# A change to a kernel

A Trainium2 kernel in raw Bass. Each change is traced through the code before it is run; then its result is given, and at the end why.

## The inputs

From the reference program:

~~~python
D_MODEL = 2048
BATCH = 1
SEQ = 256
DEPTH = 1
CHUNK = 64
N_META = 16
HEAD_DIM = 128
SB_HEADS = 8
FOX_HEADS = 8
SB_WIDTH = SB_HEADS * HEAD_DIM
FOX_WIDTH = FOX_HEADS * HEAD_DIM
MIX_WIDTH = SB_WIDTH + FOX_WIDTH
C_IN = 3 * SB_WIDTH + 4 * FOX_WIDTH + FOX_HEADS
Q_BLOCK = 128
PEER_HEADS = 8
PEER_TOPK = 16
N_KEYS = 128
N_EXPERTS = N_KEYS * N_KEYS
D_KEY = 256
PEER_BLOCK = 128
EPS = 1e-6
N_ATTN_HEADS = 8
ATTN_WIDTH = N_ATTN_HEADS * HEAD_DIM
MOBA_BLOCK = 256
MOBA_TOPK = 3
Q_CHUNK = 32
ROPE_THETA = 10000.0
SSM_WIDTH = D_MODEL // 2
SSM_GROUP = 16
SSM_GROUPS = SSM_WIDTH // SSM_GROUP
SSM_STATE = 64
FFN_HIDDEN = 5632
CONV_WIDTH = 3
N_BRANCHES = 2
N_MOD = 6
IN_WIDTH = 3 * ATTN_WIDTH + SSM_WIDTH + N_BRANCHES * D_MODEL
NEG_INF = -1e30
_drawn_inputs = setup_inputs
def setup_inputs(seed=0):
    out = dict(first_inputs(seed))
    for name, value in second_inputs(seed + 1).items():
        if name != "x":
            out[name + "_2"] = value
    return out
def setup_inputs(seed=0):
    import zlib
    import numpy as np
    out = dict(_drawn_inputs(seed))
    spreads = {}
    factors = {'fox_q_gain': 4.75,
     'fox_k_gain': 5.353,
     'sb_out_gain': 2.991,
     'fox_out_gain': 4.491,
     'norm_ffn': 2.714,
     'b_mod_2': 7.94,
     'norm1_g_2': 8.0,
     'q_norm_g_2': 8.0,
     'k_norm_g_2': 8.0,
     'ssm_lambda_re_2': 64.0,
     'ssm_lambda_im_2': 64.0,
     'ssm_log_dt_2': 64.0,
     'ssm_b_re_2': 64.0,
     'ssm_b_im_2': 64.0,
     'ssm_c_re_2': 64.0,
     'ssm_c_im_2': 64.0,
     'w_glu_2': 3.336,
     'b_glu_2': 196.793,
     'norm2_g_2': 8.0,
     'conv_b_2': 33.473}
    for name, (base, spread) in spreads.items():
        noise = np.random.default_rng([zlib.crc32(name.encode()), seed]).standard_normal(out[name].shape)
        drawn = base * np.exp(spread * noise) if base else spread * noise
        out[name] = __import__('jax').numpy.asarray(drawn.astype(out[name].dtype))
    for name, factor in factors.items():
        out[name] = (out[name] * factor).astype(out[name].dtype)
    return out
~~~

## The kernel

This version passes the check below. Parts that the changes do not touch are left out, as marked.

~~~python
from contextlib import ExitStack, contextmanager
import numpy as np
import concourse.bass as bass
from concourse import mybir
F32 = mybir.dt.float32
F32R = mybir.dt.float32r
I32 = mybir.dt.int32
U32 = mybir.dt.uint32
ALU = mybir.AluOpType
ACT = mybir.ActivationFunctionType
AX = mybir.AxisListType
P = 128
SEQ = 256
META = 16
KEYS = META + SEQ
D = 2048
KC = D // P
HEADS = 8
RING = 4
HALF = 1024
PAIRS = 2
SCALE = float(P) ** -0.5
EPS = 1e-6
TOPK = 16
N_SUB = 128
SLOTS = HEADS * TOPK
# ... lines 27 to 34 stand in the diff
INV_2PI = 0.15915494309189535
TWO_PI_PARTS = (6.28125, 2029 / 2.0**20, 2 * np.pi - 6.28125 - 2029 / 2.0**20)
PI_BELOW = 3.1415925
STREAM = [("w_in", 112), ("w_out", 32), ("w_query", 32), ("peer_u", 256), ("peer_v", 256), ("w_in_2", 128),
          ("w_glu", 8), ("w_attn_br", 16), ("w_ssm_br", 16), ("w_out_2", 32), ("w_up", 176), ("w_down", 88)]
FIRST = {}
_n = 0
for _name, _halves in STREAM:
    FIRST[_name] = _n
# ... lines 44 to 46 left out
class Steps:
    def __init__(self, eng, sem):
        self.eng, self.sem, self.done, self.turn = eng, sem, 0, 0
    def link(self, ins):
        ins.then_inc(self.sem, 1)
        self.done += 1
        self.eng.wait_ge(self.sem, self.turn + self.done)
    @contextmanager
    def loop(self, turns, links):
        with self.eng.Fori(0, turns) as i:
            before, self.turn = self.done, i * links
            yield i
            assert self.done - before == links, (self.done - before, links)
            self.turn = 0
# ... lines 61 to 63 left out
def build(nc, d, out, last_stage=99):
    ctx = ExitStack()
    with ctx:
        def sb(name, shape, dt=F32):
            return ctx.enter_context(nc.sbuf_tensor(name, shape, dt))
        def sem(name):
            return ctx.enter_context(nc.semaphore(name))
        at = -(-nc.sbuf_base // 32) * 32
        arena = sb("arena", [P, 2 * KC * KEYS])
# ... lines 73 to 85 left out
        mod = sb("mod", [P, N_MOD * KC])
        gmod = sb("gmod", [P, KC])
        rstd = sb("rstd", [P, 2, KEYS])
        small = sb("small", [P, 44])
# ... lines 90 to 99 left out
        def region(start, *shape):
            n = 1
            for s in shape:
                n *= s
            assert start + n <= 128 * SEQ
            v = big[:, start:start + n]
            if len(shape) == 1:
                return v
            names = "abcd"[:len(shape)]
            return v.rearrange(f"p ({' '.join(names)}) -> p {' '.join(names)}",
                               **{k: s for k, s in zip(names, shape)})
# ... lines 111 to 121 left out
        modring = region(B1, MOD_RING, D)
        modacc = region(B1 + 32 * KEYS, MOD_FIRST, D)
# ... lines 124 to 138 left out
        a1 = [attention_parts(big, B1), attention_parts(arena, 0)]
        sums_of = [small[:, 0:8], small[:, 36:44]]
# ... lines 141 to 147 left out
        cand = region(T0 + 512, 256)
        oneh = region(T0 + 768, 16, 16)
        sel = region(T0 + 1024, 3, 2, SLOTS)
        sel8 = region(T0 + 1024, 3, 2 * HEADS, TOPK)
        best = region(T0 + 1024 + 768, 16)
        hTf = arena
        oneA = hTf[:, 0:2048].rearrange("p (g t i) -> p g t i", g=4, t=4)
# ... lines 155 to 168 stand in the diff
        cst = region(B2 + 768, 2, 2, 4, 32)
        cc = region(B2 + 1280, 3, 4, 32)
        ct = region(B2 + 1664, 2, 4, 32)
        ysum = region(B2 + 1920, SEQ)
        wide_tile = lambda v: v.rearrange("p (a b) -> p a b", a=4)
        s5_p, s5_q, s5_zr, s5_zi, s5_ta, s5_tb = (region(B2 + 2176 + 1024 * k, 4, SEQ) for k in range(6))
        s5_cos = [region(B2 + 2176 + 1024 * k, 4, SEQ) for k in (6, 7)]
        s5_ang, s5_num = (wide_tile(arena[:, 1024 * k:1024 * (k + 1)]) for k in (0, 1))
        s5_sin = [wide_tile(arena[:, 1024 * k:1024 * (k + 1)]) for k in (2, 3)]
        s5_out = [wide_tile(arena[:, 1024 * k:1024 * (k + 1)]) for k in (4, 5, 6, 7)]
        glug = region(B2, 8, SEQ)
        mtmp = region(B2 + 2048, 2, SEQ)
        h2b = region(B2 + 2560, KC, SEQ)
        sqb = region(B2 + 6656, KC, SEQ)
        act = region(0, FC, SEQ)
        cva = region(B2, SEQ)
        cgt = region(B2 + 256, SEQ)
        keysx = region((TAIL - 8) * SEQ, D)
# ... lines 187 to 195 left out
        x_in = sem("x_in")
        pool_steps = sem("pool_steps")
        consts_ready = sem("consts_ready")
        dve_steps = sem("dve_steps")
        act_steps = sem("act_steps")
        squares = sem("squares")
        sums = sem("sums")
# ... lines 203 to 208 stand in the diff
        flog = sem("flog")
        flog_in = sem("flog_in")
        flog_abs = sem("flog_abs")
        flog_ln = sem("flog_ln")
        decay_ready = sem("decay_ready")
        head_sq = sem("head_sq")
        head_sum = sem("head_sum")
# ... lines 216 to 219 left out
        sb_staged, sb_z, sb_soft, sb_v, sb_log, sb_after, sb_logw, sb_expw, sb_w, sb_out = (
            sem("sb_" + n) for n in "staged z soft v log after logw expw w out".split())
        sb_free, fa_free, ma_free = (sem(n + "_free") for n in ("sb", "fa", "ma"))
        fa_staged, fa_scores, fa_v, fa_max, fa_exp, fa_p, fa_pt, fa_ptc, fa_out = (
            sem("fa_" + n) for n in "staged scores v max exp p pt ptc out".split())
        ma_staged, ma_scores, ma_v, ma_max, ma_exp, ma_p, ma_pt, ma_ptc, ma_out = (
            sem("ma_" + n) for n in "staged scores v max exp p pt ptc out".split())
        msq, msum, mvar, mrstd, merged_ready = (sem("m_" + n) for n in "sq sum var rstd ready".split())
        x1_ready = sem("x1_ready")
        keys_in = sem("keys_in")
        sx_done = sem("sx_done")
        sx_copied = sem("sx_copied")
        best_ready, best_exp, picks_done, picks_turned, picks_ready = (
            sem("pk_" + n) for n in "best exp done turned ready".split())
        hots, weighted, gates_done, gates_used = (sem("g_" + n) for n in "hots weighted done used".split())
        experts_done = sem("experts_done")
        x2_ready = sem("x2_ready")
# ... lines 237 to 242 stand in the diff
        gated = sem("gated")
        m_done = sem("m_done")
        x3_ready = sem("x3_ready")
        up_pre, up_silu, act_ready = (sem("up_" + n) for n in "pre silu ready".split())
        y_ready = sem("y_ready")
        y_out = sem("y_out")
        block = ctx.enter_context(nc.Block())
        stage = lambda n: n <= last_stage
        @block.sync
        def _(sp):
# ... lines 253 to 255 left out
            done_at = {"w_in": 1, "w_out": 4, "w_query": 5, "peer_u": 6, "peer_v": 7, "w_in_2": 8, "w_glu": 11,
                       "w_attn_br": 11, "w_ssm_br": 11, "w_out_2": 11, "w_up": 12, "w_down": 12}
            for name, halves in STREAM:
                cutoff = not stage(done_at[name])
                with sp.Fori(0, 1 if cutoff else halves // RING) as g:
                    for s in range(RING):
                        sp.wait_ge(lo_ready, g * (2 * RING) + 2 * (FIRST[name] + s + 1))
# ... lines 263 to 270 left out
        def _(pool):
# ... lines 272 to 290 left out
            if stage(1):
                with pool.Fori(0, MOD_FIRST) as part:
                    for kc in range(KC):
                        pool.wait_ge(modw_used, part * KC + kc + 1)
                        pool.dma_start(modring[:, kc % MOD_RING, :],
                                       d["w_mod"][part * KC + kc]).then_inc(modw_in[kc % MOD_RING], 16)
# ... lines 297 to 302 left out
            if stage(7):
                with pool.Fori(0, SEQ // 16) as g:
                    for b in range(4):
                        pool.wait_ge(hots, g * 8 + b * 2 + 2)
                        pool.tensor_tensor(oneA[:, b, :, :], oneA[:, b, :, :],
                                           picked[:, 2, bass.ds(g * 16 + b * 4, 4)].unsqueeze(2).to_broadcast([P, 4, P]),
                                           ALU.mult).then_inc(weighted, 1)
            if stage(8):
# ... lines 311 to 326 stand in the diff
                pe.wait_ge(sem_in, value)
                for c in range(n):
                    last = pe.matmul(PS[:, bank, at:at + width], ones[:, :], of[:, c, :], start=c == 0, stop=c == n - 1)
                last.then_inc(sem_out, 1)
            def three(out, hi, lo, rhi, rlo, start, stop, **more):
                pe.matmul(out, hi, rhi, start=start, stop=False, **more)
                pe.matmul(out, hi, rlo, start=False, stop=False, **more)
                return pe.matmul(out, lo, rhi, start=False, stop=stop, **more)
            def dense(name, chunk0, width, turns=None):
                h0_ = FIRST[name]
                o = KEYS - width
                n = dict(STREAM)[name] // 8
                with pe.Fori(*(turns or (0, n))) as g:
                    for c in range(4):
                        pe.wait_ge(banks_free, g * 4 + (chunk0 + c + 1))
                        for half in range(2):
                            for kc in range(8):
                                if kc % 4 == 0:
                                    pe.wait_ge(lo_ready, g * 16 + 2 * (RING + h0_ + 2 * c + half) + kc // 4 + 1)
                                at_ = slice(kc * P, (kc + 1) * P)
                                last = three(PS[:, c, 0:width], whi[:, half, at_], wlo[:, half, at_],
                                             hhi[:, half * 8 + kc, o:], hlo[:, half * 8 + kc, o:],
                                             half == 0 and kc == 0, half == 1 and kc == 7)
                                if kc % 4 == 3:
                                    last.then_inc(quarters_used, 1)
            def dense_half(name, chunk0, base):
                h0_ = FIRST[name]
                with pe.Fori(0, dict(STREAM)[name] // 8) as g:
                    for c in range(8):
                        pe.wait_ge(banks_free, g * 8 + (chunk0 + c + 1))
                        for kc in range(8):
                            if kc % 4 == 0:
                                pe.wait_ge(lo_ready, g * 16 + 2 * (RING + h0_ + c) + kc // 4 + 1)
                            at_ = slice(kc * P, (kc + 1) * P)
                            last = three(PS[:, c % 4, 0:SEQ], whi[:, c % 2, at_], wlo[:, c % 2, at_],
                                         hhi[:, base + kc, META:], hlo[:, base + kc, META:], kc == 0, kc == 7)
                            if kc % 4 == 3:
                                last.then_inc(quarters_used, 1)
            def spread(name, turns, first, staged):
                h0_ = FIRST[name]
# ... lines 367 to 380 left out
                if first:
                    body(0, True)
                with pe.Fori(1 if first else 0, turns) as g:
                    body(g, False)
            def softmax_heads(a, keys, kbase, src, staged, scores, v_ready, p_ready, pt, ptc, done, decays):
                nk = -(-keys // P)
                width = [min(P, keys - P * j) for j in range(nk)]
                with pe.Fori(0, HEADS // 2) as g:
                    for b in range(2):
                        h, B = g * 2 + b, 3 * b
                        pe.wait_ge(staged, g * 4 + (b * 2 + 2))
                        pe.wait_ge(fa_free if decays else ma_free, g * 2 + (b + 1))
# ... lines 393 to 419 left out
            def sum_mod(acc, first, parts):
                for n in range(parts * KC):
                    last = pe.matmul(PS[:, 6, first * KC + n:first * KC + n + 1], acc[:, n * P:(n + 1) * P], ones[:, 0:1],
# ... lines 423 to 425 left out
            if stage(1):
                sum_features(sq0, KC, 7, KEYS, 0, squares, 1, sums)
                pe.wait_ge(in_f32, 4)
                for kc in range(KC):
                    last = pe.matmul(PS[0:HEADS, 5, 0:KEYS], wf[:, kc, :], h0[:, kc, :], start=kc == 0, stop=kc == KC - 1)
# ... lines 431 to 433 left out
            if stage(2):
# ... lines 435 to 440 left out
                pe.wait_ge(modw_used, MOD_FIRST * KC + MOD_RING)
                sum_mod(modacc.rearrange("p a b -> p (a b)"), 0, MOD_FIRST)
                with pe.Fori(0, HEADS // 2) as g:
                    for b in range(2):
                        pe.wait_ge(sb_staged, g * 6 + (b * 3 + 3))
                        pe.wait_ge(sb_free, g * 2 + (b + 1))
# ... lines 447 to 471 left out
            if stage(4):
                for part in range(2):
                    pe.wait_ge(msq, 2)
                    for c in range(8):
                        last = pe.matmul(PS[:, 7, part * SEQ:(part + 1) * SEQ], ones[:, :],
                                         sq1[:, part * 8 + c, 0:SEQ], start=c == 0, stop=c == 7)
# ... lines 478 to 501 left out
            if stage(7):
                with pe.Fori(0, SEQ // 16) as g:
# ... lines 504 to 508 left out
                                             start=True, stop=True)
                        last.then_inc(gates_done, 1)
                pe.wait_ge(gates_used, 4 + SEQ // 4)
                spread("peer_v", N_SUB // 4, True, 0)
            if stage(8):
                pe.wait_ge(experts_done, 1)
                sum_features(sqb, KC, 7, SEQ, 0, squares, 3, sums)
# ... lines 516 to 527 stand in the diff
                with pe.Fori(0, 8) as g:
                    for b in range(2):
                        pe.wait_ge(rot_done, g * 2 + b + 1)
                        pe.matmul(PS[:, b, 0:SEQ], swap[:, :], p2[:, g * 2 + b, :], start=True, stop=True).then_inc(swapped, 1)
                softmax_heads(a2, SEQ, 8, p2, ma_staged, ma_scores, ma_v, ma_p, ma_pt, ma_ptc, ma_out, False)
            if stage(10):
                def project(g, c):
                    pe.wait_ge(bc_in[c % 2], (g + c // 2) * 32 + 32)
                    pe.wait_ge(s5_u, g * 2 + (c + 1))
                    for q in range(4):
                        for part in range(2):
                            last = pe.matmul(PS[:, q, part * SEQ:(part + 1) * SEQ],
                                             bst[32 * q:32 * q + 32, c % 2, part, :], ust[32 * q:32 * q + 32, :],
                                             start=True, stop=True)
                    last.then_inc(s5_bu, 1)
# ... lines 543 to 548 stand in the diff
                    last.then_inc(s5_y, 1)
                project(0, 0)
                with pe.Fori(0, 3) as g:
                    for b in range(2):
                        project(g, b + 1)
                        read_out(g, b)
                project(3, 1)
# ... lines 556 to 567 left out
            if stage(12):
# ... lines 569 to 571 left out
                pe.wait_ge(act_ready, FC + 1)
                spread("w_down", FC // 4, True, N_SUB)
        @block.scalar
        def _(sc):
            s = Steps(sc, act_steps)
            f = sc.activation
            def split(g, first, n):
                for k in range(2):
                    m = first + n + k
                    sc.wait_ge(raw_in[m % RING], g * 32 + 16 * (m // RING + 1))
                    for q in range(2):
                        sc.wait_ge(quarters_used, g * 16 + (2 * m + q + 1))
                        f(whi[:, m % PAIRS, quarter(q)], raw[:, m % RING, quarter(q)], ACT.Copy).then_inc(hi_ready, 1)
            def copy_out(name, chunk0, tiles, at, dst, func, width):
                with sc.Fori(0, tiles // 4) as g:
                    for k in range(4):
                        split(g, FIRST[name] + 2 * at, 2 * k + 2)
                        sc.wait_ge(quarters_used, g * 16 + 2 * (PAIRS + FIRST[name] + 2 * (at + k + 1)))
                        f(dst(g * 4 + (at + k)), PS[:, k, 0:width], func).then_inc(banks_free, 1)
            def split_only(name, tiles):
                with sc.Fori(0, tiles // 4) as g:
                    for k in range(4):
                        split(g, FIRST[name], 2 * k + 2)
# ... lines 595 to 599 left out
            def spread_in(name, turns, of, staged, last):
                def body(g, end):
                    for k in range(4):
                        if not (end and k == 3):
                            sc.wait_ge(quarters_used, g * 16 + 2 * (PAIRS + FIRST[name] + 2 * k))
                            f(hhi[:, (k + 1) % 2, META:], of(g * 4 + (k + 1)), ACT.Copy).then_inc(stage_hi, 1)
                        if not (end and last and k == 3):
                            split(g, FIRST[name], 2 * k + 2)
                f(hhi[:, 0, META:], of(0), ACT.Copy).then_inc(stage_hi, 1)
                with sc.Fori(0, turns - 1) as g:
# ... lines 610 to 614 left out
            def softmax_heads(a, keys, scores, v_ready, mx, ex, pt, ptc):
                nk = -(-keys // P)
                with sc.Fori(0, HEADS // 2) as g:
# ... lines 618 to 637 left out
            if stage(1):
                f(small[:, 8:24], vecs[:, V_C:V_C + KC], ACT.Silu).then_inc(c_ready, 1)
# ... lines 640 to 648 left out
            if stage(2):
                sc.wait_ge(banks_free, 4 + 56)
                sc.wait_ge(modw_used, MOD_FIRST * KC + MOD_RING)
# ... lines 652 to 694 left out
            if stage(6):
                def gelus(g, start, k):
                    split(g, FIRST["peer_u"] + 2 * start, 2 * k + 2)
                    sc.wait_ge(quarters_used, g * 16 + 2 * (PAIRS + FIRST["peer_u"] + 2 * (start + k + 1)))
                    f(ga[:, g * 4 + (start + k), :], PS[:, k, 0:SEQ], ACT.Gelu).then_inc(banks_free, 1)
                def gelu_out(start, turns):
                    with sc.Fori(0, turns) as g:
                        for k in range(4):
                            gelus(g, start, k)
                with sc.Fori(0, 16) as u:
# ... lines 705 to 707 left out
                    f(best, best, ACT.Exp, bias=small[:, 6:7], accum_out=small[:, 7:8]).then_inc(best_exp, 1)
# ... lines 709 to 713 left out
            if stage(7):
                sc.wait_ge(gates_used, 4 + SEQ // 4)
                spread_in("peer_v", N_SUB // 4, lambda j: ga[:, j, :], 0, last_stage == 7)
                sc.wait_ge(quarters_used, 2 * (PAIRS + FIRST["w_in_2"]))
                sc.dma_start(x2[:, :, :], d["x1"]).then_inc(x1_back, 16)
            if stage(8):
                sc.wait_ge(experts_done, 1)
                sc.wait_ge(x2_ready, 1)
                sc.dma_start(convw, d["convw"]).then_inc(lam_in, 16)
                sc.dma_start(posi, d["pos"]).then_inc(lam_in, 16)
                sc.dma_start(lamp[:, 0:3, :], d["lam"]).then_inc(lam_in, 16)
                f(sqb[:, :, :], x2[:, :, :], ACT.Square).then_inc(squares, 1)
                root(3)
                split_input(SPLITS["h2"], h2b, 0, 4, META)
# ... lines 728 to 734 stand in the diff
            if stage(9):
                sc.wait_ge(ang_ready, 1)
                s.link(f(sinr, angr, ACT.Sin))
                s.link(f(cosr, angr, ACT.Sin, scale=0.5))
                f(cosr, cosr, ACT.Square).then_inc(sin_ready, 1)
                softmax_heads(a2, SEQ, ma_scores, ma_v, ma_max, ma_exp, ma_pt, ma_ptc)
            if stage(10):
# ... lines 742 to 745 left out
                f(sq2[:, 12, 0:32], lamp[:, 4, :], ACT.Sin).then_inc(lam_c, 1)
                f(sq2[:, 13, 0:32], lamp[:, 4, :], ACT.Sin, scale=0.5).then_inc(lam_c, 1)
                sc.wait_ge(s5_lam, 1)
                def angles(g, c):
                    for q in range(4):
                        f(s5_num[:, q, :], ramp[:, :], ACT.Copy, scale=lamp[:, 2, bass.ds(g * 8 + (c * 4 + q), 1)])
                    for q in range(4):
                        last = f(s5_ang[:, q, :], ramp[:, :], ACT.Copy,
# ... lines 754 to 759 stand in the diff
                    f(s5_cos[c % 2], s5_cos[c % 2], ACT.Copy, scale=-2.0, bias=1.0).then_inc(s5_sinr, 1)
                def gelu(g, c):
                    sc.wait_ge(s5_ys, g * 2 + (c + 1))
                    f(p2[:, g * 2 + (c + 24), :], ysum, ACT.Gelu_apprx_tanh).then_inc(s5_gel, 1)
                angles(0, 0)
                angles(0, 1)
                with s.loop(3, 6) as g:
# ... lines 767 to 771 left out
            if stage(11):
                split_input(SPLITS["h3"], p2[:, 24:32, :], 0, 8, META)
                split_input(SPLITS["ys0"], p2[:, 0:8, :], 8, 8, META)
                for k in range(8):
                    if k % 2 == 0:
                        split(0, FIRST["w_glu"], k + 2)
                    sc.wait_ge(quarters_used, 2 * (PAIRS + FIRST["w_glu"] + k + 1))
# ... lines 779 to 785 left out
            if stage(12):
# ... lines 787 to 790 left out
                with sc.Fori(0, 22) as g:
                    for k in range(4):
                        split(g, FIRST["w_up"], 2 * k + 2)
                        sc.wait_ge(quarters_used, g * 16 + 2 * (PAIRS + FIRST["w_up"] + 2 * (k + 1)))
                        sc.wait_ge(act_ready, g * 2 + k // 2 + 1)
# ... lines 796 to 800 left out
                sc.wait_ge(act_ready, FC + 1)
                spread_in("w_down", FC // 4, lambda j: act[:, j, :], N_SUB, True)
        @block.vector
        def _(dv):
# ... lines 805 to 808 left out
            def hold():
                dv.memset(small[:, 30:31], 0.0)
            def split(g, first, n):
                for k in range(2):
                    m = first + n + k
                    for q in range(2):
                        dv.wait_ge(hi_ready, g * 16 + (2 * m + q + 1))
                        dv.tensor_tensor(wlo[:, m % PAIRS, quarter(q)], raw[:, m % RING, quarter(q)],
                                         whi[:, m % PAIRS, quarter(q)], ALU.subtract).then_inc(lo_ready, 1)
            def split_only(name, tiles):
                with dv.Fori(0, tiles // 4) as g:
                    for k in range(4):
                        split(g, FIRST[name], 2 * k + 2)
# ... lines 822 to 827 left out
            def spread_in(name, turns, of, staged, last):
                def body(g, end):
                    for k in range(4):
# ... lines 831 to 834 left out
                        if not (end and last and k == 3):
                            split(g, FIRST[name], 2 * k + 2)
                dv.wait_ge(stage_hi, staged + 1)
                dv.tensor_tensor(hlo[:, 0, META:], of(0), hhi[:, 0, META:], ALU.subtract).then_inc(stage_lo, 1)
                with dv.Fori(0, turns - 1) as g:
                    body(g, False)
                body(turns - 1, True)
            def normalise(turn, width, x, h, group0, gain, shift=None):
                o = KEYS - width
                dv.wait_ge(sums, turn)
                link(dv.tensor_scalar(rstd[:, 1, 0:width], PS[:, 7, 0:width], 1.0 / D, EPS, ALU.mult, ALU.add))
                dv.reciprocal(rstd[:, 0, 0:width], rstd[:, 1, 0:width]).then_inc(var_ready, 1)
                if turn == 1:
# ... lines 848 to 850 left out
                dv.wait_ge(rstd_ready, turn)
                for c in range(KC):
# ... lines 853 to 857 left out
                    if c % 4 == 3:
                        dv.memset(small[:, 26:27], 0.0).then_inc(in_f32, 1)
                        dv.wait_ge(in_f32, group0 + c // 4 + 1)
                split_input(group0, h, 0, 4, o)
            def head_norms(turn, sq, rs, src, base, width, gains):
                for n in range(16):
                    dv.wait_ge(head_sum, turn * 16 + n + 1)
                    dv.tensor_scalar(rs[:, n, :], PS[:, n % 4, 0:width], 1.0 / P, EPS, ALU.mult, ALU.add).then_inc(head_var, 1)
                dv.wait_ge(head_var, turn * 17 + 16)
                dv.reciprocal(rs[:, :, :], rs[:, :, :]).then_inc(head_var, 1)
                dv.wait_ge(head_rstd, turn + 1)
# ... lines 869 to 873 left out
                dv.wait_ge(qk_ready, turn * 2 + 2)
# ... lines 875 to 896 left out
                link(dv.tensor_scalar(num, num, ROUND, -ROUND, ALU.add, ALU.add))
                for c in TWO_PI_PARTS:
                    link(dv.scalar_tensor_tensor(ang, num, -float(c), ang, ALU.mult, ALU.add))
                return dv.tensor_scalar(ang, ang, PI_BELOW, -PI_BELOW, ALU.min, ALU.max)
            link(dv.memset(ones[:, :], 1.0))
            link(dv.memset(rstd[:, :, :], 1.0))
            dv.memset(small[:, 26:27], 0.0).then_inc(lo_ready, 2 * RING)
# ... lines 904 to 910 stand in the diff
            dv.wait_ge(vecs_in, 32)
            dv.wait_ge(x_in, 16)
            vec = lambda c: vecs[:, c:c + 1]
            if stage(1):
# ... lines 915 to 934 stand in the diff
                dv.wait_ge(mod_summed, 1)
                n = MOD_FIRST * KC
                link(dv.tensor_tensor(mod[:, 0:n], PS[:, 6, 0:n], vecs[:, V_BMOD:V_BMOD + n], ALU.add))
                dv.tensor_scalar(logf, PS[0:HEADS, 5, 0:KEYS], vecs[0:HEADS, V_BF:V_BF + 1], None, ALU.add).then_inc(flog_in, 1)
                dv.wait_ge(flog_ln, 1)
                link(dv.scalar_tensor_tensor(logf, logf, 0.0, logt, ALU.min, ALU.subtract))
                link(dv.tensor_tensor_scan(sumf, ones[0:HEADS, 0:1].to_broadcast([HEADS, KEYS]), logf, 0.0, ALU.mult, ALU.add))
# ... lines 942 to 948 left out
                with s.loop(HEADS // 2, 6) as g:
# ... lines 950 to 970 left out
                    for b in range(2):
                        dv.wait_ge(sb_out, g * 2 + (b + 1))
                        move(p1[:, g * 2 + b, META:], PS[:, 3 * b + 2, 0:SEQ]).then_inc(sb_free, 1)
                dv.wait_ge(sb_free, HEADS + 2)
            if stage(3):
                softmax_heads(a1, KEYS, p1, 24, 40, META, fa_staged, fa_scores, fa_max, fa_exp, fa_p, fa_out, fa_free)
                dv.memset(small[:, 26:27], 0.0).then_inc(fa_staged, 1)
            if stage(4):
# ... lines 979 to 989 left out
                dv.memset(small[:, 26:27], 0.0).then_inc(in_f32, 4)
                split_input(SPLITS["h"], hm, 0, 4, META)
                dv.wait_ge(x0_again, 16)
                with dv.Fori(0, 4) as g:
                    for k in range(4):
                        split(g, FIRST["w_out"], 2 * k + 2)
                        dv.wait_ge(quarters_used, g * 16 + 2 * (PAIRS + FIRST["w_out"] + 2 * (k + 1)))
# ... lines 997 to 1002 left out
            if stage(6):
                dv.wait_ge(sx_copied, 8)
                v1, v2, vb = (small_t[:, k, :] for k in range(3))
                with s.loop(16, 28) as u:
                    split(u, FIRST["peer_u"], 2)
# ... lines 1008 to 1022 left out
                    split(u, FIRST["peer_u"], 4)
# ... lines 1024 to 1028 left out
                    link(dv.tensor_scalar(small[:, 6:7], vb[:, 0:1], -1.0, None, ALU.mult))
# ... lines 1030 to 1035 left out
                    dv.memset(small[:, 26:27], 0.0).then_inc(best_ready, 1)
                    link(dv.max_index(idx[:, 2, 8:16], vb[:, 8:16], st2))
                    split(u, FIRST["peer_u"], 6)
# ... lines 1039 to 1048 left out
                    link(dv.reciprocal(small[:, 27:28], small[:, 7:8]))
                    link(dv.tensor_scalar(small_t[:, 9, :], best, small[:, 27:28], None, ALU.mult))
                    split(u, FIRST["peer_u"], 8)
                    for c in range(3):
                        move(sel8[:, c, u, :], small_t[:, 7 + c, :]).then_inc(picks_done, 1)
                with dv.Fori(16, TAIL // 4) as g:
                    for k in range(4):
                        split(g, FIRST["peer_u"], 2 * k + 2)
# ... lines 1057 to 1060 left out
                with dv.Fori(TAIL // 4, N_SUB // 4) as g:
                    for k in range(4):
                        split(g, FIRST["peer_u"], 2 * k + 2)
            if stage(7):
                dv.wait_ge(picks_ready, 6)
                dv.wait_ge(banks_free, 4 + 216)
                dv.wait_ge(quarters_used, 2 * (PAIRS + FIRST["peer_v"]))
                dv.memset(small[:, 26:27], 0.0).then_inc(gates_used, 4)
                def one_hots(g, b):
                    for side, one in ((1, oneB), (0, oneA)):
                        dv.tensor_tensor(one[:, b % 4, :, :], ramp[:, 0:P].unsqueeze(1).to_broadcast([P, 4, P]),
                                         picked[:, side, bass.ds(g * 16 + b * 4, 4)].unsqueeze(2).to_broadcast([P, 4, P]),
                                         ALU.is_equal).then_inc(hots, 1)
                def apply_gates(g, b):
                    dv.wait_ge(gates_done, g * 4 + b + 1)
                    part = ga[:, :, bass.ds(g * 16 + b * 4, 4)]
                    dv.tensor_tensor(part, part, PS[:, b, :].rearrange("p (t j) -> p j t", t=4),
# ... lines 1078 to 1080 left out
                with dv.Fori(0, SEQ // 16 - 1) as g:
# ... lines 1082 to 1090 left out
                dv.wait_ge(quarters_used, 2 * (PAIRS + FIRST["w_in_2"]))
                dv.wait_ge(x1_back, 16)
                link(dv.tensor_tensor(x2[:, :, :], x2[:, :, :], PS[:, :, :].rearrange("p a (b t) -> p (a b) t", b=2), ALU.add))
                dv.memset(small[:, 26:27], 0.0).then_inc(experts_done, 1)
                dv.memset(small[:, 27:28], 0.0).then_inc(x2_ready, 1)
            if stage(8):
                link(dv.scalar_tensor_tensor(gmod[:, :], mod[:, 16:32], 1.0, vecs[:, V_N1:V_N1 + KC], ALU.add, ALU.mult))
# ... lines 1098 to 1114 stand in the diff
                dv.wait_ge(mod_summed, 2)
                n = MOD_FIRST * KC
                link(dv.tensor_tensor(mod[:, n:], PS[:, 6, n:N_MOD * KC], vecs[:, V_BMOD + n:V_BMOD + N_MOD * KC], ALU.add))
                link(dv.tensor_copy(numr, posi))
                link(dv.tensor_scalar(angr, numr, vec(V_FREQ), None, ALU.mult))
                link(dv.tensor_scalar(numr, angr, INV_2PI, None, ALU.mult))
                reduce_angle(angr, numr).then_inc(ang_ready, 1)
# ... lines 1122 to 1124 left out
                with s.loop(8, 4) as g:
                    for b in range(2):
# ... lines 1127 to 1129 left out
                        dv.tensor_tensor(p2[:, g * 2 + b, :], p2[:, g * 2 + b, :], numr, ALU.add).then_inc(rot_done, 1)
                        dv.wait_ge(rot_done, g * 2 + b + 2)
                softmax_heads(a2, SEQ, p2, 0, 16, 0, ma_staged, ma_scores, ma_max, ma_exp, ma_p, ma_out, ma_free)
            if stage(10):
                lr, li, dt, mag, phi = (lamp[:, k, :] for k in range(5))
                t = [sq2[:, 8 + k, 0:32] for k in range(4)]
                sn, sh = sq2[:, 12, 0:32], sq2[:, 13, 0:32]
# ... lines 1137 to 1161 left out
                dv.memset(small[:, 26:27], 0.0).then_inc(s5_lam, 1)
# ... lines 1163 to 1165 left out
                def output(g, c):
                    dv.wait_ge(s5_y, g * 2 + (c + 1))
                    dv.wait_ge(s5_gel, g * 2 + c + 1)
                    link(dv.scalar_tensor_tensor(ysum, p2[:, g * 2 + (c + 24), :], vecs[:, bass.ds(g * 2 + (c + V_D), 1)],
                                                 PS[:, 4, 0:SEQ], ALU.mult, ALU.add))
                    dv.memset(small[:, 27:28], 0.0).then_inc(s5_ys, 1)
                def chunk(g, c, first=False, last=False):
                    cos, sin = s5_cos[c % 2], s5_sin[c % 2]
# ... lines 1174 to 1179 stand in the diff
                    dv.tensor_tensor(s5_ta, sin, bim, ALU.mult)
                    dv.tensor_tensor(s5_q, cos, bim, ALU.mult)
                    link(dv.tensor_tensor(s5_tb, sin, bre, ALU.mult))
                    if not last:
                        move(ust, p2[:, g * 2 + (c + 25), :]).then_inc(s5_u, 1)
                    dv.tensor_tensor(s5_p, s5_p, s5_ta, ALU.add)
                    link(dv.tensor_tensor(s5_q, s5_q, s5_tb, ALU.subtract))
                    for q in range(4):
                        decay = mag[:, bass.ds(g * 8 + (c * 4 + q), 1)].to_broadcast([P, SEQ])
                        dv.tensor_tensor_scan(s5_zr[:, q, :], decay, s5_p[:, q, :], 0.0, ALU.mult, ALU.add)
                        i = dv.tensor_tensor_scan(s5_zi[:, q, :], decay, s5_q[:, q, :], 0.0, ALU.mult, ALU.add)
# ... lines 1191 to 1196 stand in the diff
                    link(dv.tensor_tensor(ct[:, 0, :, :], ci, wide(cim, g, c), ALU.mult))
                    dv.tensor_tensor(cc[:, 2, :, :], ct[:, 0, :, :], cc[:, 0, :, :], ALU.subtract)
                    link(dv.tensor_tensor(cc[:, 0, :, :], cc[:, 0, :, :], ct[:, 0, :, :], ALU.subtract))
                    dv.tensor_tensor(cc[:, 1, :, :], cr, wide(cim, g, c), ALU.mult)
# ... lines 1201 to 1209 stand in the diff
                chunk(0, 0, first=True)
                with s.loop(3, 22) as g:
                    for b in range(2):
                        chunk(g, b + 1)
                chunk(3, 1, last=True)
                output(3, 1)
                dv.wait_ge(s5_gel, 9)
            if stage(11):
                dv.memset(small[:, 26:27], 0.0).then_inc(in_f32, 2)
                split_input(SPLITS["h3"], p2[:, 24:32, :], 0, 8, META)
                split_input(SPLITS["ys0"], p2[:, 0:8, :], 8, 8, META)
                for k in range(4):
                    split(0, FIRST["w_glu"], 2 * k + 2)
                with dv.Fori(0, 2) as g:
                    for k in range(8):
                        if k % 2 == 0:
                            split(g, FIRST["w_attn_br"], k + 2)
                        dv.wait_ge(quarters_used, g * 16 + 2 * (PAIRS + FIRST["w_attn_br"] + k + 1))
# ... lines 1228 to 1231 left out
                dv.memset(small[:, 27:28], 0.0).then_inc(in_f32, 1)
                split_input(SPLITS["ya"], p2[:, 24:32, :], 0, 8, META)
                with s.loop(2, 8) as g:
                    for k in range(8):
                        if k % 2 == 0:
                            split(g, FIRST["w_ssm_br"], k + 2)
                        dv.wait_ge(quarters_used, g * 16 + 2 * (PAIRS + FIRST["w_ssm_br"] + k + 1))
# ... lines 1239 to 1242 left out
                dv.memset(small[:, 26:27], 0.0).then_inc(in_f32, 2)
                split_input(SPLITS["ys"], h2b, 0, 8, META)
                with dv.Fori(0, 4) as g:
                    for k in range(4):
                        split(g, FIRST["w_out_2"], 2 * k + 2)
                        dv.wait_ge(quarters_used, g * 16 + 2 * (PAIRS + FIRST["w_out_2"] + 2 * (k + 1)))
                        dv.scalar_tensor_tensor(x2[:, g * 4 + k, :], PS[:, k, 0:SEQ], mod[:, bass.ds(g * 4 + (32 + k), 1)],
                                                x2[:, g * 4 + k, :], ALU.mult, ALU.add).then_inc(banks_free, 1)
            if stage(12):
# ... lines 1252 to 1254 left out
                with s.loop(22, 4) as g:
                    for k in range(4):
                        split(g, FIRST["w_up"], 2 * k + 2)
# ... lines 1258 to 1263 left out
                        if k % 2 == 1:
                            dv.wait_ge(banks_free, g * 4 + (4 + 336 + k + 1))
                            dv.wait_ge(up_silu, g * 2 + (k // 2 + 1))
                            dv.tensor_tensor(act[:, g * 2 + k // 2, :], cva, cgt, ALU.mult).then_inc(act_ready, 1)
# ... lines 1268 to 1272 left out
                dv.memset(small[:, 26:27], 0.0).then_inc(y_ready, 16)
INPUTS = ("x", "vecs", "convw", "w_f", "keys", "pos", "lam", "s5_b", "s5_c", "w_mod") + tuple(n for n, _ in STREAM)
def kernel(x, meta_tokens, norm_mix, w_in, b_forget, fox_q_gain, fox_k_gain, sb_out_gain, fox_out_gain, w_out,
           norm_ffn, peer_w_query, peer_sub_keys, peer_u, peer_v, c_2, positions_2, w_mod_2, b_mod_2, norm1_g_2,
           w_in_2, q_norm_g_2, k_norm_g_2, ssm_lambda_re_2, ssm_lambda_im_2, ssm_log_dt_2, ssm_b_re_2, ssm_b_im_2,
# ... lines 1278 to 1309 left out
    a["peer_v"] = np.asarray(peer_v)[0].reshape(N_SUB, N_SUB, D).transpose(1, 0, 2)
    a["peer_v"] = rows_of(a["peer_v"])
    a["w_mod"] = np.asarray(w_mod_2)[0].reshape(KC, P, N_MOD, D).transpose(2, 0, 1, 3).reshape(N_MOD * KC, P, D)
    a["w_in_2"] = chunks(np.asarray(w_in_2)[0])
# ... lines 1314 to 1324 left out
    s5_b = np.zeros((8, 4, 2, 16, 2, 2, half), np.float32)
    s5_c = np.zeros((8, 2, half, 2, 4, 2, 16), np.float32)
    for part, (b, c) in enumerate(((ssm_b_re_2, ssm_c_re_2), (ssm_b_im_2, ssm_c_im_2))):
        b = np.asarray(b)[0].reshape(8, 4, 2, half, 16)
        c = np.asarray(c)[0].reshape(8, 4, 2, 16, half)
        for g in range(2):
            s5_b[:, :, g, :, part, g, :] = b[:, :, g].transpose(0, 1, 3, 2)
            s5_c[:, g, :, part, :, g, :] = c[:, :, g].transpose(0, 3, 1, 2)
    a["s5_b"] = s5_b.reshape(8, P, 2, P)
    a["s5_c"] = s5_c.reshape(8, P, 2, 4, 32)
# ... lines 1335 to 1344 left out
    return r.results[0]["y_dram"].transpose(2, 1, 0).reshape(1, SEQ, D)
~~~

## The check

Each version is built for the chip and then run in the instruction-level simulator with its race detector on. The run must end, and the outputs must be finite and agree with the reference within bounds. A version can fail by a data race, a semaphore race, a deadlock, NaN or inf, wrong values, a read of memory that it has not written, or a refusal by the build. The simulator fills memory that was never written with NaN and refuses most reads of bytes that still belong to an earlier tile. The race detector takes semaphore waits and drains, with what follows from them, as order. Queue order serves between TensorE's matmuls and transposes, except in the row-tile case below; on another engine it does not order a compute instruction's write after an earlier compute instruction's read, whatever the distance. It also counts as data races, when nothing orders them, two engines on one PSUM bank and 32-partition quadrant, reads included; two matmuls from different row tiles of one tiling mode into one bank and quadrant; and two Pool instructions in which different Q7 cores both read or both write the same 16 partitions, the cores being counted from each operand's start partition. A wait on an engine's compute instruction covers its earlier compute instructions. Most reads of SBUF or PSUM bytes last written under another tensor's name are refused, padding included.

## Change 1, to the kernel above

~~~diff
--- before.py
+++ after.py
@@ -27,8 +27,9 @@
 FFN = 5632
 FC = FFN // P
 N_MOD = 6
-MOD_FIRST = 4
+MOD_FIRST = 3
 MOD_RING = 4
+MOD_LATE_RING = 2
 NEG = -1e30
 LOWEST = -3.0e38
 ROUND = 12582912.0
@@ -155,14 +156,14 @@
         oneB = hTf[:, 2048:4096].rearrange("p (g t i) -> p g t i", g=4, t=4)
         p2 = region(0, 64, SEQ)
         B2 = 64 * SEQ
-        sq2 = region(B2, 16, SEQ)
-        rs2 = region(B2 + 4096, 16, SEQ)
+        sq2 = arena[:, 0:16 * SEQ].rearrange("p (a b) -> p a b", a=16)
+        rs2 = arena[:, 16 * SEQ:32 * SEQ].rearrange("p (a b) -> p a b", a=16)
         cosr = region(B2 + 8192, SEQ)
         sinr = region(B2 + 8448, SEQ)
         angr = region(B2 + 8704, SEQ)
         numr = region(B2 + 8960, SEQ)
-        modlring = region(B2, MOD_RING, D)
-        modlate = region(B2 + MOD_RING * D, N_MOD - MOD_FIRST, D)
+        modlring = region(B2, MOD_LATE_RING, D)
+        modlate = region(B2 + 12288 - (N_MOD - MOD_FIRST) * D, N_MOD - MOD_FIRST, D)
         a2 = [attention_parts(big, B2), a1[1]]
         ust = region(B2, SEQ)
         bst = region(B2 + 256, 2, 2, P)
@@ -203,6 +204,7 @@
         var_ready = sem("var_ready")
         rstd_ready = sem("rstd_ready")
         modw_in = [sem(f"modw_in{s}") for s in range(MOD_RING)]
+        modl_in = [sem(f"modl_in{s}") for s in range(MOD_LATE_RING)]
         modw_used = sem("modw_used")
         c_ready = sem("c_ready")
         mod_summed = sem("mod_summed")
@@ -237,6 +239,7 @@
         ang_ready, sin_ready, rot_sq, swapped, rot_done = (sem("r_" + n) for n in "ang sin sq swapped done".split())
         lam_in, lam_a, lam_b, lam_c, lam_d = (sem("l_" + n) for n in "in a b c d".split())
         bc_in = [sem(f"s5_bcin{s}") for s in range(2)]
+        s5_z, s5_xp = sem("s5_z"), sem("s5_xp")
         bc_used, s5_lam, s5_raw, s5_u, s5_bu, s5_angr, s5_sinr, s5_x, s5_y, s5_ys, s5_gel = (
             sem("s5_" + n) for n in "bcused lam raw u bu ang sin x y ys gelu".split())
         glu_ready = sem("glu_ready")
@@ -311,16 +314,26 @@
                 pool.wait_ge(in_ready, SPLITS["h3"])
                 with pool.Fori(MOD_FIRST, N_MOD) as part:
                     for kc in range(KC):
-                        pool.wait_ge(modw_used, part * KC + kc + 1)
-                        pool.dma_start(modlring[:, kc % MOD_RING, :],
-                                       d["w_mod"][part * KC + kc]).then_inc(modw_in[kc % MOD_RING], 16)
+                        pool.wait_ge(modw_used, part * KC + (kc + MOD_RING - MOD_LATE_RING + 1))
+                        pool.dma_start(modlring[:, kc % MOD_LATE_RING, :],
+                                       d["w_mod"][part * KC + kc]).then_inc(modl_in[kc % MOD_LATE_RING], 16)
             if stage(10):
                 pool.wait_ge(ma_out, HEADS)
-                with pool.Fori(0, 4) as g:
-                    for b in range(2):
+                for b in range(2):
+                    pool.dma_start(bst[:, b, :, :], d["s5_b"][b]).then_inc(bc_in[b], 16)
+                    pool.dma_start(cst[:, b, :, :, :], d["s5_c"][b]).then_inc(bc_in[b], 16)
+                def turn_back(g, b):
+                    pool.wait_ge(s5_z, g * 2 + (b + 1))
+                    pool.tensor_tensor(s5_out[2], s5_cos[b], s5_zi, ALU.mult)
+                    pool.tensor_tensor(s5_out[3], s5_sin[b], s5_zr, ALU.mult).then_inc(s5_xp, 1)
+                with pool.Fori(0, 3) as g:
+                    for b in range(2):
+                        turn_back(g, b)
                         pool.wait_ge(bc_used, g * 2 + (b + 1))
-                        pool.dma_start(bst[:, b, :, :], d["s5_b"][g * 2 + b]).then_inc(bc_in[b], 16)
-                        pool.dma_start(cst[:, b, :, :, :], d["s5_c"][g * 2 + b]).then_inc(bc_in[b], 16)
+                        pool.dma_start(bst[:, b, :, :], d["s5_b"][g * 2 + (b + 2)]).then_inc(bc_in[b], 16)
+                        pool.dma_start(cst[:, b, :, :, :], d["s5_c"][g * 2 + (b + 2)]).then_inc(bc_in[b], 16)
+                turn_back(3, 0)
+                turn_back(3, 1)
         @block.tensor
         def _(pe):
             def sum_features(of, n, bank, width, at, sem_in, value, sem_out):
@@ -516,12 +529,12 @@
                 pe.wait_ge(in_ready, SPLITS["h3"])
                 dense("w_in_2", 216, SEQ)
                 pe.wait_ge(head_sq, 2)
-                pe.wait_ge(modw_used, N_MOD * KC + MOD_RING)
                 pe.wait_ge(banks_free, 4 + 280)
                 for n in range(16):
                     if n >= 4:
                         pe.wait_ge(head_var, 17 + n - 3)
                     pe.matmul(PS[:, n % 4, 0:SEQ], ones[:, :], sq2[:, n, :], start=True, stop=True).then_inc(head_sum, 1)
+                pe.wait_ge(modw_used, N_MOD * KC + MOD_RING)
                 sum_mod(modlate.rearrange("p a b -> p (a b)"), MOD_FIRST, N_MOD - MOD_FIRST)
             if stage(9):
                 pe.wait_ge(qk_ready, 4)
@@ -543,6 +556,8 @@
                 def read_out(g, c):
                     pe.wait_ge(s5_x, g * 2 + (c + 1))
                     for q in range(4):
+                        if q == 0:
+                            pe.wait_ge(s5_xp, g * 2 + (c + 1))
                         for n, part in enumerate((0, 2, 1, 1)):
                             last = pe.matmul(PS[32 * q:32 * q + 32, 4, 0:SEQ], cc[:, part, q, :], s5_out[n][:, q, :],
                                              start=n == 0, stop=n == 3)
@@ -728,7 +743,6 @@
                 copy_out("w_in_2", 216, 32, 0, lambda c: p2[:, c, :], ACT.Copy, SEQ)
                 copy_out("w_in_2", 216, 32, 32, lambda c: p2[:, c, :], ACT.Sigmoid, SEQ)
                 sc.wait_ge(banks_free, 4 + 280)
-                sc.wait_ge(modw_used, N_MOD * KC + MOD_RING)
                 f(sq2[:, :, :], p2[:, 0:16, :], ACT.Square).then_inc(head_sq, 1)
                 sc.wait_ge(head_var, 17 + 17)
                 f(rs2[:, :, :], rs2[:, :, :], ACT.Sqrt).then_inc(head_rstd, 1)
@@ -754,6 +768,8 @@
                                  scale=lamp[:, 4, bass.ds(g * 8 + (c * 4 + q), 1)])
                     last.then_inc(s5_raw, 1)
                     sc.wait_ge(s5_angr, g * 2 + (c + 1))
+                    if c >= 2:
+                        sc.wait_ge(s5_xp, g * 2 + (c - 1))
                     s.link(f(s5_sin[c % 2], s5_ang, ACT.Sin))
                     s.link(f(s5_cos[c % 2], s5_ang, ACT.Sin, scale=0.5))
                     s.link(f(s5_cos[c % 2], s5_cos[c % 2], ACT.Square))
@@ -904,7 +920,7 @@
             dv.memset(gmod[:, 15:16], 0.0).then_inc(quarters_used, 2 * PAIRS)
             dv.memset(small[:, 27:28], 0.0).then_inc(banks_free, 4)
             dv.memset(small[:, 28:29], 0.0).then_inc(modw_used, MOD_RING)
-            for n, one in enumerate((s5_gel, sb_free, sb_free, fa_free, fa_free, ma_free, ma_free, rot_done, bc_used, bc_used, act_ready)):
+            for n, one in enumerate((s5_gel, sb_free, sb_free, fa_free, fa_free, ma_free, ma_free, rot_done, act_ready)):
                 dv.memset(gmod[:, n:n + 1], 0.0).then_inc(one, 1)
             dv.memset(small[:, 29:30], 0.0).then_inc(consts_ready, 1)
             dv.wait_ge(consts_ready, 2)
@@ -915,20 +931,20 @@
                 normalise(1, KEYS, x0, h0, 0, lambda c: vec(V_MIX + c))
                 dv.wait_ge(c_ready, 1)
                 done = 0
-                with dv.Fori(0, 2) as turn:
-                    for n in range(MOD_FIRST // 2 * KC):
-                        half_of, kc = n // KC, n % KC
-                        if n % 8 != 7:
-                            split(turn * 7, 0, 2 * (n - n // 8) + 2)
-                        part = turn * (MOD_FIRST // 2) + half_of
-                        dv.wait_ge(modw_in[n % MOD_RING], (turn * (MOD_FIRST // 2 * KC // MOD_RING) + (n // MOD_RING + 1)) * 16)
-                        dv.wait_ge(modw_used, turn * (MOD_FIRST // 2 * KC) + (n + MOD_RING))
+                with dv.Fori(0, MOD_FIRST) as part:
+                    for kc in range(KC):
+                        split(part * 4, 0, 2 * kc + 2)
+                        dv.wait_ge(modw_in[kc % MOD_RING], part * (KC // MOD_RING * 16) + (kc // MOD_RING + 1) * 16)
+                        dv.wait_ge(modw_used, part * KC + (kc + MOD_RING))
                         if kc == 0:
                             i = dv.tensor_scalar(modacc[:, part, :], modring[:, 0, :], small[:, 8:9], None, ALU.mult)
                         else:
-                            i = dv.scalar_tensor_tensor(modacc[:, part, :], modring[:, n % MOD_RING, :],
+                            i = dv.scalar_tensor_tensor(modacc[:, part, :], modring[:, kc % MOD_RING, :],
                                                         small[:, 8 + kc:9 + kc], modacc[:, part, :], ALU.mult, ALU.add)
                         i.then_inc(modw_used, 1)
+                with dv.Fori(0, 2) as g:
+                    for k in range(4):
+                        split(g, 96, 2 * k + 2)
             if stage(2):
                 head_norms(0, sq1, rs1, p1, 24, KEYS, (V_QG, V_KG))
                 dv.wait_ge(flog, 1)
@@ -1098,17 +1114,22 @@
                 normalise(3, SEQ, x2, h2b, SPLITS["h2"], lambda c: gmod[:, c:c + 1], lambda c: mod[:, c:c + 1])
                 with dv.Fori(0, N_MOD - MOD_FIRST) as part:
                     for kc in range(KC):
-                        split(part * 8, FIRST["w_in_2"], 4 * kc + 2)
-                        dv.wait_ge(modw_in[kc % MOD_RING],
-                                   part * (KC // MOD_RING * 16) + (MOD_FIRST * KC // MOD_RING + kc // MOD_RING + 1) * 16)
+                        split(part * 5, FIRST["w_in_2"], 2 * (kc + (kc + 3) // 4) + 2)
+                        dv.wait_ge(modl_in[kc % MOD_LATE_RING],
+                                   part * (KC // MOD_LATE_RING * 16) + (kc // MOD_LATE_RING + 1) * 16)
                         dv.wait_ge(modw_used, part * KC + (MOD_FIRST * KC + kc + MOD_RING))
                         if kc == 0:
                             i = dv.tensor_scalar(modlate[:, part, :], modlring[:, 0, :], small[:, 8:9], None, ALU.mult)
                         else:
-                            i = dv.scalar_tensor_tensor(modlate[:, part, :], modlring[:, kc % MOD_RING, :],
+                            i = dv.scalar_tensor_tensor(modlate[:, part, :], modlring[:, kc % MOD_LATE_RING, :],
                                                         small[:, 8 + kc:9 + kc], modlate[:, part, :], ALU.mult, ALU.add)
                         i.then_inc(modw_used, 1)
-                        split(part * 8, FIRST["w_in_2"], 4 * kc + 4)
+                        if kc % 4 == 0:
+                            split(part * 5, FIRST["w_in_2"], 2 * (kc + (kc + 3) // 4 + 1) + 2)
+                split(15, FIRST["w_in_2"], 2)
+                split(15, FIRST["w_in_2"], 4)
+                split(15, FIRST["w_in_2"], 6)
+                split(15, FIRST["w_in_2"], 8)
                 head_norms(1, sq2, rs2, p2, 0, SEQ, (V_QG2, V_KG2))
             if stage(9):
                 dv.wait_ge(lam_in, 48)
@@ -1174,6 +1195,8 @@
                     if not last:
                         dv.wait_ge(s5_raw, g * 2 + (c + 2))
                         reduce_angle(s5_ang, s5_num).then_inc(s5_angr, 1)
+                    if not first:
+                        dv.wait_ge(s5_xp, g * 2 + c)
                     dv.wait_ge(s5_sinr, g * 2 + (c + 1))
                     dv.wait_ge(s5_bu, g * 2 + (c + 1))
                     dv.tensor_tensor(s5_p, cos, bre, ALU.mult)
@@ -1191,6 +1214,7 @@
                     link(i)
                     if not first:
                         output(g, c - 1)
+                    dv.memset(small[:, 28:29], 0.0).then_inc(s5_z, 1)
                     dv.wait_ge(bc_in[c % 2], (g + c // 2) * 32 + 32)
                     cr, ci = cst[:, c % 2, 0, :, :], cst[:, c % 2, 1, :, :]
                     dv.tensor_tensor(cc[:, 0, :, :], cr, wide(cre, g, c), ALU.mult)
@@ -1201,9 +1225,8 @@
                     link(dv.tensor_tensor(ct[:, 1, :, :], ci, wide(cre, g, c), ALU.mult))
                     dv.scalar_tensor_tensor(cc[:, 1, :, :], cc[:, 1, :, :], -1.0, ct[:, 1, :, :],
                                             ALU.mult, ALU.subtract).then_inc(bc_used, 1)
-                    for n, (turn_by, z) in enumerate(((cos, s5_zr), (sin, s5_zi), (cos, s5_zi), (sin, s5_zr))):
-                        i = dv.tensor_tensor(s5_out[n], turn_by, z, ALU.mult)
-                    i.then_inc(s5_x, 1)
+                    dv.tensor_tensor(s5_out[0], cos, s5_zr, ALU.mult)
+                    dv.tensor_tensor(s5_out[1], sin, s5_zi, ALU.mult).then_inc(s5_x, 1)
                 move(ust, p2[:, 24, :]).then_inc(s5_u, 1)
                 dv.wait_ge(s5_raw, 1)
                 reduce_angle(s5_ang, s5_num).then_inc(s5_angr, 1)
~~~

### Trace

1. The hunks in diff order:
- MOD_FIRST 4→3, plus MOD_LATE_RING=2.
- sq2/rs2 move from big to arena 0..4096 and 4096..8192. modlring becomes B2..B2+4096. modlate becomes B2+6144..B2+12288.
- New semaphores are modl_in[2], s5_z and s5_xp.
- Pool gets a late mod ring with shifted waits. In stage 10 it preloads slots 0 and 1 and runs `turn_back` multiplies.
- PE's late modw_used wait moves behind the head sums, to just before `sum_mod`, and `read_out` waits on s5_xp.
- ACT drops one modw_used wait and gains an s5_xp wait in `angles`.
- DVE drops two bc_used seeds, gets new stage 1 and stage 8 loops, waits s5_xp, increments s5_z, and leaves two s5_out products to Pool.

2. Stage 1 splits. `split(part * 4, 0, 2 * kc + 2)`: part 0 covers halves 2..33, part 1 (base 32) 34..65, part 2 (base 64) 66..97. The tail `split(g, 96, 2 * k + 2)` covers 98..105 and 106..113. That makes 112 halves, ending at 113, the same as the old 2 x 7 x 8. The bases 32 and 96 are multiples of RING and PAIRS, so the static slots agree.

3. Stage 1 ring. modw_used is seeded 4. The DVE wait `part * KC + (kc + 4)` is 4 at the start, 20 at part 1, and 51 at part 2, kc 15; the final value is 52. modw_in per slot asks 16..64, then 80..128, then 144..192, with 12 loads per slot. PE waits for 3*16+4=52 before summing. This agrees.

4. Is any mod column needed too early? The first sum fills 0..47. gmod reads 16..31, the stage 8 shift reads 0..15, and 32.. is read at w_out_2. The late sum writes bank 6 columns 48..95 and DVE reads n=48 to 96. Every column is covered.

5. Late ring. Pool waits `part * KC + (kc + 3)`: at part 3, kc 0 and 1 need 51 and 52, met at once; kc 2 needs 53, which is the first late use. So slot kc%2 is rewritten only after its reader. DVE waits modl_in 16 for kc 0 and 1, 32 for kc 2 and 3, 128 at kc 15; part 1 starts at 144. Eight loads per slot per part fit. The in-place accumulate waits 52, 53, ... up to 99; the final count is 100 = N_MOD*KC+4, which PE awaits.

6. Late splits. Per part the offsets are kc 0: 2 and 4; kc 1: 6; kc 2: 8; kc 3: 10; kc 4: 12 and 14; kc 5: 16; kc 12: 32 and 34; kc 15: 40. Twenty splits are 40 halves, that is five units, so part 1 starts at 42. After part 2, 120 halves are done, and `split(15, ...)` with 2, 4, 6, 8 finishes 128. No gap or repeat.

7. Does modlate land on live bytes? h2b is B2+2560..6656 and sqb B2+6656..10752. Pool loads only after `in_ready, SPLITS["h3"]`, and DVE writes modlate only after a modl_in wait, so the h2b reads are over. sqb's PE readers precede `sums`, awaited in normalise. The whole span ends at B2+12288, as before.

8. The late sum comes after the head sums, so head_sum does not cover it. Could cosr..numr at B2+8192..9216 overwrite modlate before PE reads it? DVE has `dv.wait_ge(mod_summed, 2)` before the numr copy, and ACT writes sinr only after ang_ready. Head norms use p2 and arena. Bank 6 is apart from banks 0..3 of the head sums, and the stage 9 heads use B=0 or 3, so they stay below 6.

9. sq2/rs2 in arena. ACT drops its modw_used wait because its target no longer overlaps the ring. It writes after banks_free 284, that is after all of w_in_2; stage 7's oneA/oneB readers finished before experts_done. a2[1] uses arena only later. Where posi and lamp live is left out; nothing printed puts them in arena 0..8192.

10. Stage 10 scratch: sq2 rows 8..13 are now arena 2048.. to 3360, the bytes of s5_sin. The first sin write needs `s5_angr`, which DVE raises after all the lambda work and after `s5_lam`. s5_num and s5_ang occupy 0..2048, disjoint. Could cre or cim be among those rows? In the old layout s5_p covered rows 9 to 12 and would have destroyed them, and the row 8 bytes lay under ysum; the definitions are left out, but values placed there could not have survived before either.

11. bst/cst loading. Slots 0 and 1 load without a credit after ma_out 8. bc_used now starts at 0; chunk j raises it to j+1, and Pool at (g,b) waits 2g+b+1, then loads chunk 2g+b+2, ending with 6 and 7. bc_used follows the chunk's s5_bu wait and its cst reads, so PE and DVE are done with the slot. bc_in reaches 32, 64, 96, 128 per slot, as the waits ask.

12. Pool operands. `s5_out[2] = cos*zi` and `s5_out[3] = sin*zr` match the removed list; all are SBUF [P,4,256], legal on Pool, with equal start partitions. s5_z is incremented after `link(i)` for the scans, and DVE had awaited s5_sinr, so z, cos and sin are ready. Overwriting s5_out[2:4] of chunk j-1: the s5_z memset follows `output(g, c - 1)`, which waits s5_y, so PE has read them. For j=0, Pool itself waited ma_out 8.

13. Reverse hazards. DVE chunk j waits s5_xp >= j before new scans: j=1 needs 1, j=7 (3,1) needs 7. ACT rewriting sin/cos slot j%2 waits s5_xp >= j-1, so turn_back(j-2) is done: j=2 needs 1, j=7 (g=2,c=3) needs 6. DVE's own reads of j-2 precede s5_angr j. PE waits s5_x and s5_xp j+1 before reading all four products. The single s5_xp increment sits on the second multiply; a wait covers the earlier one.

14. Deadlock for j=2: ACT needs xp 1, hence z 1 from chunk 0, which has no output and needs only angle 0, bu 1 and raw 2. Chunk 1 raises angr 3 before waiting xp 1. Pool's turn_back(1) follows bc_used 1, raised in chunk 0 after z 1. PE project(2) needs the load after bc_used 1, with no turn_back(1) in between. At the end turn_back(3,0) and (3,1) meet z 7 and 8. Every edge points backward. No link was added or removed, so `s.loop(3, 22)` keeps its count.

15. The riskiest new access is Pool's read of z and cos/sin beside DVE and ACT rewriting them; the s5_xp waits at j and j-1 close it. What remains is the unprinted placement of posi and lamp. The forecast is a pass.

Verdict before the run: it passes the check (chance of passing: 85 in 100).

### Result

The version passed the check.

## Why change 1 passed

A near version failed with a data race:

~~~text
RaceCondition: Single-core race (core 0)
WRITE(arena) without proper synchronization with prior op READ(arena) which is Pool instruction #185, but this WRITE is only synchronized with Pool instructions through #131.
Prior Instruction I-1033 :  PL TensorTensor out=[dt.float32@arena_set+7168:[[8704, 128], [1, 1024]]] in=[dt.float32@arena_set+2048:[[8704, 128], [1, 1024]], dt.float32@big_set+20608:[[32768, 128], [1, 1024]]] op=AluOpType.mult  update:S[s5_xp]++1
[cut]
~~~

From that version to this one:

~~~diff
--- before.py
+++ after.py
@@ -769,4 +769,6 @@
                     last.then_inc(s5_raw, 1)
                     sc.wait_ge(s5_angr, g * 2 + (c + 1))
+                    if c >= 2:
+                        sc.wait_ge(s5_xp, g * 2 + (c - 1))
                     s.link(f(s5_sin[c % 2], s5_ang, ACT.Sin))
                     s.link(f(s5_cos[c % 2], s5_ang, ACT.Sin, scale=0.5))
~~~

The products `cos * s5_zi` and `sin * s5_zr` moved from DVE to Pool, so the `s5_sin` and `s5_cos` slots, which DVE still reads for the other two products, gained a reader on Pool. Before, `s5_angr` covered it: DVE raised it for chunk j inside chunk j-1, after its own products of chunk j-2, so ACT could rewrite slot j%2. Now that count says nothing of Pool's `turn_back` of j-2. DVE's own `s5_xp` wait in chunk j-1 comes after `reduce_angle(...).then_inc(s5_angr, 1)`, so `s5_angr` carries Pool's progress only through j-3.

ACT's `if c >= 2: sc.wait_ge(s5_xp, g * 2 + (c - 1))` closes this: it demands j-1 increments, so `turn_back` 0 to j-2 are complete. Chunk 2 asks for 1, chunk 7 for 6.

The near version lacks exactly those two lines. Its message names the Pool read: input `arena` +2048 is `s5_sin[0]`, `big` +20608 is `s5_zr`, output +7168 is `s5_out[3]`, updating `s5_xp`. The write is cut off; likely it is ACT's `ACT.Sin` into `s5_sin[c % 2]`.

The rule comes from the code and the message: a write needs a wait that reaches the other engine's last read. The Trainium skill's architecture page also calls unsynchronised access by two engines a real hazard; no chip was run.

The trace in hindsight. The forecast was right. Step 13 decided it: it set ACT's wait at j-1 against `turn_back(j-2)` and gave chunk 2 needing 1 and chunk 7 needing 6, which recount correctly. Step 12 covered Pool's inputs and the reuse of `s5_out[2]` and `s5_out[3]`, and step 14 the new cycle risk. Steps 8, 9 and 10 rested partly on left-out lines: the banks of the attention heads, the places of `posi` and `lamp`, and the place of `cre` and `cim`. The pass settles these doubts for the simulator only. Step 13 did not say why `s5_angr` alone falls short, reaching Pool only through j-3, which is what the near version shows.

To carry over. When a product moves to another engine, list each double-buffered operand it reads and check that the engine refilling that slot waits on the new reader's semaphore, or on a count that another engine raised after waiting for the new reader, not merely on a count from the old reader. Where that count is raised before its own engine waits for the new reader, work out which chunk it really covers.
